# A change to a kernel

A Trainium2 kernel in raw Bass. Each change is traced through the code before it is run; then its result is given, and at the end why.

## The inputs

From the reference program:

~~~python
D_MODEL = 1024
BATCH = 1
SEQ = 512
DEPTH = 1
CTX_LEN = 256
GRID_W = 64
EPS = 1e-6
MIX_WIDTH = D_MODEL
GLA_WIDTH = MIX_WIDTH // 2
DIFF_WIDTH = MIX_WIDTH - GLA_WIDTH
GLA_HEADS = 4
GLA_DV = GLA_WIDTH // GLA_HEADS
GLA_DK = GLA_DV // 2
GLA_QK = GLA_HEADS * GLA_DK
GLA_GATE_RANK = 16
GLA_GATE_NORM = 16.0
GLA_CHUNK = 64
DIFF_HEADS = 4
DIFF_DV = DIFF_WIDTH // DIFF_HEADS
DIFF_DH = DIFF_DV // 2
ROPE_BASE = 10000.0
ROPE_AXIS_DIM = DIFF_DH // 2
Q_BLOCK = 128
FFN_HIDDEN = ((8 * D_MODEL // 3 + 255) // 256) * 256
IN_SIZES = (GLA_QK, GLA_QK, GLA_WIDTH, GLA_WIDTH, 2 * GLA_GATE_RANK, DIFF_WIDTH, DIFF_WIDTH, DIFF_WIDTH)
W_IN_COLS = sum(IN_SIZES)
CHUNK = 64
D_FF = 2816
A_HEADS = 8
A_HEAD_DIM = 64
A_Q_W = A_HEADS * A_HEAD_DIM
IDX_HEADS = 8
IDX_DIM = 64
TOPK_MAX = 256
B_HEADS = 8
QK_NOPE = 64
QK_ROPE = 32
V_DIM = 64
Q_LORA = 384
KV_LORA = 256
B_V_W = B_HEADS * V_DIM
ROPE_THETA = 10000.0
NUM_BUCKETS = 32
MAX_DISTANCE = 128
IN_COLS = sum(IN_SIZES_2)
def setup_inputs(seed=0):
    out = dict(first_inputs(seed))
    for name, value in second_inputs(seed + 1).items():
        if name != "x":
            out[name + "_2"] = value
    return out
def setup_inputs(seed=0):
    import zlib
    import numpy as np
    out = dict(_drawn_inputs(seed))
    spreads = {}
    factors = {'b_mod': 3.929,
     'norm1_g': 8.0,
     'gla_gate_bias': 8.0,
     'gla_norm_g': 8.0,
     'diff_q_norm_g': 8.0,
     'diff_k_norm_g': 8.0,
     'diff_lambda_q': 8.0,
     'diff_lambda_k': 8.0,
     'diff_norm_g': 36.022,
     'norm2_g': 8.0,
     'b_ada_2': 4.072,
     'g_ffn1_2': 8.0,
     'g_mix_2': 7.828,
     'g_cq_2': 8.0,
     'w_uq_2': 3.414,
     'g_ckv_2': 8.0,
     'w_uk_2': 3.861,
     'rel_bias_2': 20.722,
     'g_ffn2_2': 7.447}
    for name, (base, spread) in spreads.items():
        noise = np.random.default_rng([zlib.crc32(name.encode()), seed]).standard_normal(out[name].shape)
        drawn = base * np.exp(spread * noise) if base else spread * noise
        out[name] = __import__('jax').numpy.asarray(drawn.astype(out[name].dtype))
    for name, factor in factors.items():
        out[name] = (out[name] * factor).astype(out[name].dtype)
    return out
~~~

## The kernel

This version passes the check below. Parts that the changes do not touch are left out, as marked.

~~~python
import math
from contextlib import ExitStack
import numpy as np
import concourse.bass as bass
from concourse import mybir
F32 = mybir.dt.float32
F32R = mybir.dt.float32r
BF16 = mybir.dt.bfloat16
I32 = mybir.dt.int32
U32 = mybir.dt.uint32
ALU = mybir.AluOpType
ACT = mybir.ActivationFunctionType
AX = mybir.AxisListType.X
P = 128
D = 1024
KD = D // P
N = 512
NCTX = 256
NALL = NCTX + N
NT, NTC, NTA = N // P, NCTX // P, NALL // P
# ... lines 21 to 23 left out
HEADS = 4
GLA_DK, DV, DIFF_DH = 64, 128, 64
LEVELS = [64, 32, 16, 8, 4, 2, 1]
GRID_W = 64
# ... lines 28 to 70 left out
def build(nc, A):
    ctx = ExitStack()
    sems = {}
    def S(name):
        if name not in sems:
            sems[name] = ctx.enter_context(nc.semaphore(name))
        return sems[name]
# ... lines 78 to 97 left out
    hh = sb("hh", [P, KD, N], F32R)
    lk = [sb(f"lk{i}", [P, 2 * N]) for i in range(2)]
    top[0] -= 2 * 2 * N * 4
    og = sb("og", [P, HEADS, N])
# ... lines 102 to 104 left out
    hl = sb("hl", [P, KD, N], F32R)
# ... lines 106 to 109 left out
    sq = [sb(f"sq{i}", [P, NALL]) for i in range(2)]
    t1 = [sb(f"t1{i}", [P, NALL]) for i in range(2)]
# ... lines 112 to 119 left out
    std = {}
    rs = {}
    for n, w in (("nx", NT), ("nc", NTC), ("nq", 32), ("nk", 48), ("no", 16), ("ng", 16), ("n2", NT), ("nf1", NT),
                 ("nm", NT), ("ncq", NT), ("nckv", NT), ("nf2", NT), ("nfin", NT)):
        std[n], rs[n] = sb(f"std_{n}", [P, w]), sb(f"rs_{n}", [P, w])
# ... lines 125 to 133 left out
    rT = sb("rT", [P, HEADS, N])
    vt = sb("vt", [P, NTA, HEADS * DV])
# ... lines 136 to 174 left out
    states = sb("states", [P, 2, 2, NT + 1, DV])
    qe = sb("qe", [P, 2, 2 * N])
# ... lines 177 to 182 left out
    attnT = sb("attnT", [P, NT, HEADS, P])
    lq = [sb("lq_even", [P, 2 * N]), lq_odd]
# ... lines 185 to 268 left out
    ps = ctx.enter_context(nc.psum_tensor("ps", [P, 8, 512], F32))
    def v(name, a=0, b=None):
        o, w = VEC[name]
        return vec[:, o + a:o + (w if b is None else b)]
    def c(name, a=0, b=None):
        o, w = CST[name]
        return cst[:, o + a:o + (w if b is None else b)]
# ... lines 276 to 278 left out
    ident = c("ident")
    stream = []
    slot_of = []
    after = []
    bank_uses = [0] * 8
# ... lines 284 to 287 left out
    firsts = {}
    def landed(n):
        return S(f"landed{n % RING}"), 16 * (n // RING + 1)
    def spent(n):
        return S(f"spent{n % RING}"), n // RING + 1
    def bank_full(b):
        return S(f"bank_full{b}")
    def bank_empty(b):
        return S(f"bank_empty{b}")
# ... lines 297 to 302 left out
    def claim(pe, b, key, freed=None):
        if bank_freed[b] is not None:
            pe.wait_ge(*bank_freed[b])
        bank_uses[b] += 1
        if freed is None:
            bank_empties[b] += 1
            freed = (bank_empty(b), bank_empties[b])
        bank_freed[b] = freed
        held[key] = (b, bank_uses[b], freed)
# ... lines 312 to 314 left out
    def full(eng, key):
        b, n, _ = held[key]
        eng.wait_ge(bank_full(b), n)
        return b
    def read(eng, key):
        b, _, freed = held[key]
        eng.wait_ge(*freed)
        return b
# ... lines 323 to 335 left out
    def three_passes(pe, out, g, tile, width, rh, rl, first, last):
        hi, lo = halves_of(g)
        wh = hi[:, tile * P:tile * P + width]
        wl = lo[:, tile * P:tile * P + width]
        pairs = ((wh, rh), (wh, rl), (wl, rh))
        for i, (w, r) in enumerate(pairs):
            mm = pe.matmul(out, w, r, start=first and i == 0, stop=last and i == 2)
        return mm
    next_split = [0]
    def split_slots(act, upto):
        while next_split[0] <= upto and next_split[0] < len(slot_of):
            g = next_split[0]
            act.wait_ge(*landed(slot_of[g]))
            before = prior.get(g, g - SPLIT)
            if before is not None and before >= 0:
                act.wait_ge(*after[before])
            act.activation(halves_of(g)[0][:, :], raw[slot_of[g] % RING][:, :], ACT.Copy).then_inc(S("w_hi_ready"), 1)
            next_split[0] += 1
# ... lines 354 to 381 left out
    def modulations(dve, chunks):
        for name, j in chunks:
# ... lines 384 to 386 left out
            done = early_spent(n)[0] if ring == "early" else mod_spent(n)[0]
# ... lines 388 to 423 left out
    def first_modulations_vector(dve):
# ... lines 425 to 427 left out
        bias = v("b_mod", 0, 2 * KD).rearrange("p (q j) -> p q j", q=4)
# ... lines 429 to 434 left out
    def norm_starts(key, chunks, gated=0):
# ... lines 436 to 439 left out
    def norm(key, what, count):
        return S("norm_" + what), norm_base[key][what] + count
    def norm_sum(pe, key, k, chunks, tokens, ba):
# ... lines 443 to 445 left out
        pe.wait_ge(*norm(key, "sq", k + 1))
# ... lines 447 to 450 left out
    def norm_tensor(pe, key, chunks, tokens, ba, bb, first=0):
# ... lines 452 to 455 left out
        pe.wait_ge(*norm(key, "rs", 1))
# ... lines 457 to 459 left out
    def norm_square(act, key, src, k, tokens, ready):
        ready(act, k)
        if k >= 2:
            act.wait_ge(*norm(key, "sq_used", k - 1))
        act.activation(sq[k % 2][:, 0:tokens], src[:, k, :], ACT.Square).then_inc(S("norm_sq"), 1)
    def roots_ahead(act):
        act.activation(root_ahead[:, :], c("eps"), ACT.Sqrt)
    def norm_root(act, key, tokens, width):
        b = full(act, key + "_ss")
        act.activation(std[key][:, :], ps[:, b, 0:tokens:P], ACT.Sqrt, bias=c("eps"), scale=1.0 / width).then_inc(bank_empty(b), 1)
    def norm_high(act, key, k, tokens, hi, shift):
        act.wait_ge(*norm(key, "t1", k + 1))
        act.activation(hi[:, k, :], t1[k % 2][:, 0:tokens], ACT.Identity, bias=shift(k)).then_inc(S("norm_hi"), 1)
    def norm_scalar(act, key, src, chunks, tokens, width, hi, shift, ready, meanwhile=None, between=None):
# ... lines 474 to 477 left out
        act.activation(std[key][:, :], ps[:, b, 0:tokens:P], ACT.Sqrt, bias=c("eps"), scale=1.0 / width).then_inc(bank_empty(b), 1)
# ... lines 479 to 482 left out
        for k in range(chunks):
            act.wait_ge(*norm(key, "t1", k + 1))
            if shift is None:
                act.activation(hi[:, k, :], t1[k % 2][:, 0:tokens], ACT.Copy).then_inc(S("norm_hi"), 1)
            else:
                act.activation(hi[:, k, :], t1[k % 2][:, 0:tokens], ACT.Identity, bias=shift(k)).then_inc(S("norm_hi"), 1)
            if between is not None:
                between(k)
    def norm_vector(dve, key, src, chunks, tokens, gains, hi, lo, shift, out=None):
        read(dve, key + "_ss")
        dve.reciprocal(rs[key][:, :], std[key][:, :]).then_inc(S("norm_rs"), 1)
        b = full(dve, key + "_rs")
        def low(k):
            dve.wait_ge(*norm(key, "hi", k + 1))
            if shift is None:
                dve.tensor_tensor(lo[:, k, :], t1[k % 2][:, 0:tokens], hi[:, k, :].bitcast(F32), ALU.subtract)\
                   .then_inc(S("norm_ready"), 1)
            else:
                dve.scalar_tensor_tensor(out=lo[:, k, :], in0=t1[k % 2][:, 0:tokens], scalar=shift(k),
                                         in1=hi[:, k, :].bitcast(F32), op0=ALU.add, op1=ALU.subtract)\
                   .then_inc(S("norm_ready"), 1)
        for k in range(chunks):
            if k >= 2 and out is None:
                dve.wait_ge(*norm(key, "ready", k - 1))
            to = out[:, k, :] if out is not None else t1[k % 2][:, 0:tokens]
            dve.scalar_tensor_tensor(out=to, in0=src[:, k, :], scalar=gains(k), in1=ps[:, b, 0:tokens],
                                     op0=ALU.mult, op1=ALU.mult).then_inc(S("norm_t1"), 1)
            if k >= 1 and out is None:
                low(k - 1)
        if out is None:
            low(chunks - 1)
    def head_norm_starts(key, gated=0):
# ... lines 515 to 578 stand in the diff
                + [("gd", 0, GD, 32, True)] + [("dv", h, DVC + h * P, P, True) for h in range(HEADS)]
                + [("gk", i, GK + i * P, P, True) for i in range(2)] + [("gv", h, GV + h * P, P, True) for h in range(HEADS)])
    AT_NC, AT_SUMS, AT_TURNS, AT_GATES = 4, 8, 17, 16
    PAIR = 2
    directions = [(d, pc) for d in range(2) for pc in range(2)]
    GATE_SCALE = 1.0 / 16.0
# ... lines 585 to 587 left out
    def projections_tensor(pe):
# ... lines 589 to 600 left out
        g0 = len(slot_of)
# ... lines 602 to 609 left out
        for i, (name, h, col, width, both) in enumerate(chunks_a):
# ... lines 611 to 618 left out
            pe.wait_ge(*spent(slot_of[g]))
            for key, b, rh, rl, tokens, key_norm in ((("x", i), i % 2, hh, hl, N, "nx"), (("c", i), 2 + i % 2, ch, cl, NCTX, "nc"))[:1 + both]:
                claim(pe, b, key)
                for k in range(KD):
                    if key == ("c", AT_SUMS + 2):
                        pe.wait_ge(*norm(key_norm, "ready", k + 1))
# ... lines 625 to 658 left out
    def gates_tensor(pe, i):
        z, pc = directions[i]
# ... lines 661 to 675 left out
        for key, cols in (("gx", slice(NCTX, NALL)), ("gc", slice(0, NCTX))):
# ... lines 677 to 697 left out
    def projections_scalar(act):
        for i, (name, h, col, width, both) in enumerate(chunks_a):
            ctx_to, x_to, func, scale = {
# ... lines 701 to 711 left out
            ins = act.activation(x_to, ps[0:width, b, 0:N], func, scale=scale).then_inc(bank_empty(b), 1)
# ... lines 713 to 776 left out
    pairs = [(h, qt) for h in range(HEADS) for qt in range(NT)]
    flat = ps[:, :, :].rearrange("p b n -> p (b n)")
    def diff_sums(pe, i):
        h, tiles, b, key = i % HEADS, (NT, NTA)[i // HEADS], 6 + i // HEADS, ("nq", "nk")[i // HEADS]
# ... lines 781 to 783 left out
        for t in range(tiles):
            at = 2 * (h * tiles + t)
            mm = pe.matmul(ps[:, b, at:at + 2], t1[i % 2][:, t * P:(t + 1) * P], c("comp"), start=True, stop=True)
        mm.then_inc(bank_full(b) if h == HEADS - 1 else S("diff_sq_used"), 1)
    def diff_square(act, i):
        h, key = i % HEADS, ("dq", "dk")[i // HEADS]
        src, at = (dq, dk)[i // HEADS], chunk_of[(key, h)]
# ... lines 791 to 807 left out
    def diff_turn(pe, i):
        h, key = i // 2, "qk"[i % 2]
# ... lines 810 to 812 left out
        w, src = (rot_k, dk[:, h, NCTX:]) if i % 2 else (rot_q, dq[:, h, :])
# ... lines 814 to 830 left out
    def diff_rotate(dve, i):
        h, key = i // 2, "qk"[i % 2]
        x, gains = (dk[:, h, NCTX:], v("dk_g")) if i % 2 else (dq[:, h, :], gain_dq[:, :])
# ... lines 834 to 852 left out
    def diff_tensor(pe, last_values):
        def scores(parts):
# ... lines 855 to 866 left out
            for a, z in ((0, 512), (512, NALL)):
                for part in parts:
                    (h, qt), comp, r = pairs[part // 2], part % 2, part % 3
                    rows = slice(64 * comp, 64 * comp + 64)
# ... lines 871 to 873 left out
        def turn(u, name, tiles, done):
# ... lines 875 to 877 left out
            for t in tiles:
                at = (t - tiles[0]) * P
                mm = pe.transpose(ps[:, 6, at:at + P], prob[u % 2][:, 0, t * P:(t + 1) * P], ident)
            mm.then_inc(bank_full(6), 1)
        def mix_values(u):
            h, qt = pairs[u]
            claim(pe, 7, ("pv", u), (S("od_ready"), u + 1))
            pe.wait_ge(S("probT_a"), u + 1)
            pe.wait_ge(S("probT_b"), u + 1)
            for t in range(NTA):
                mm = pe.matmul(ps[:, 7, 0:P], dvt[:, t, h * DV:(h + 1) * DV], probT[u % 2][:, t, :], start=(t == 0), stop=(t == NTA - 1))
            mm.then_inc(bank_full(7), 1)
# ... lines 890 to 901 left out
        for b in range(6):
            bank_freed[b] = (S("diff_exp"), max(part for part in range(2 * len(pairs)) if part % 3 == b // 2) + 1)
        head_norm_starts("no")
        norm_next["sq"] = norm_base["no"]["sq"]
        norm_next["rs"] = norm_base["no"]["rs"] + 1
        def head_squares(h):
            if h == 0:
                claim(pe, 5, "no_ss")
            pe.wait_ge(S("od_squared"), h + 1)
            for t in range(NT):
# ... lines 912 to 923 stand in the diff
                full(act, ("tB", u - 2))
            part = 2 * u + comp
            act.wait_ge(S("neg_max"), part + 1)
            o = 1024 * (part % 3)
            act.activation(prob[u % 2][:, comp, :], flat[:, o:o + NALL], ACT.Exp, bias=neg_max[u % 2][:, comp:comp + 1],
                           accum_out=diff_total[:, u, comp:comp + 1]).then_inc(S("diff_exp"), 1)
        def later_tiles(u):
# ... lines 931 to 933 left out
            act.activation(probT[u % 2][:, 4:NTA, :], ps[:, b, 0:2 * P].rearrange("p (t q) -> p t q", t=2), ACT.Copy).then_inc(S("probT_b"), 1)
        def outputs(u):
            h, qt = pairs[u]
            b = full(act, ("pv", u))
            act.activation(od[:, h, qt * P:(qt + 1) * P], ps[:, b, 0:P], ACT.Copy).then_inc(S("od_ready"), 1)
            if qt == NT - 1:
# ... lines 940 to 942 left out
                act.activation(squared[h % 3][:, :], od[:, h, :], ACT.Square).then_inc(S("od_squared"), 1)
# ... lines 944 to 946 left out
        for u in range(len(pairs)):
# ... lines 948 to 957 left out
            if u == 2:
                act.wait_ge(S("cum_ready"), len(directions))
                act.wait_ge(S("cumc_ready"), len(directions))
# ... lines 961 to 968 left out
    def key_decay(act, i):
        d, pc = directions[i]
# ... lines 971 to 978 left out
        for src, t0, tiles in sources:
            mark("edge_step", act.activation(to_edge[:, d, pc, t0:t0 + tiles], src[:, edge], ACT.Copy, scale=GATE_SCALE))
        for src, t0, tiles in sources:
            act.activation(decay[:, d, pc, t0:t0 + tiles], src[:, edge], ACT.Exp, scale=GATE_SCALE).then_inc(S("decay_ready"), 1)
        settle(act, "edge_step")
        for src, t0, tiles in sources:
            for t in range(tiles):
                ins = act.activation(sq[i % 2][:, (t0 + t) * P:(t0 + t + 1) * P], src[:, t * P:(t + 1) * P], ACT.Exp,
                                     bias=to_edge[:, d, pc, t0 + t:t0 + t + 1], scale=-GATE_SCALE)
        ins.then_inc(S("edge_decay"), 1)
    def decayed_keys(dve, i):
        d, pc = directions[i]
# ... lines 991 to 993 left out
    def diff_vector(dve):
# ... lines 995 to 1037 left out
        dve.reciprocal(rs["no"][:, :], std["no"][:, :]).then_inc(S("norm_rs"), 1)
        def low(h):
            dve.wait_ge(*norm("no", "hi", h + 1))
            dve.tensor_tensor(hl[:, 4 + h, :], t1[h % 2][:, 0:N], hh[:, 4 + h, :].bitcast(F32), ALU.subtract)\
               .then_inc(S("norm_ready"), 1)
        for h in range(HEADS):
            b = full(dve, ("no", h))
            if h >= 2:
                dve.wait_ge(*norm("no", "ready", h - 1))
            dve.scalar_tensor_tensor(out=t1[h % 2][:, 0:N], in0=od[:, h, :], scalar=gain_dn[:, :], in1=ps[:, b, :],
                                     op0=ALU.mult, op1=ALU.mult).then_inc(S("norm_t1"), 1)
# ... lines 1049 to 1051 left out
    def running_sums(dve, i):
        d, pc = directions[i]
# ... lines 1054 to 1058 left out
    def running_context(dve, i):
        d, pc = directions[i]
# ... lines 1061 to 1069 left out
    def gla_level(pe, li, banks=range(4)):
        q, k = (lq[li % 2], lk[li % 2]) if li else (gqx[:, :, :].rearrange("p c n -> p (c n)"), gkx[:, :, :].rearrange("p c n -> p (c n)"))
        for b in banks:
            at_bank = b + 4 * (li % 2)
            claim(pe, at_bank, ("level", li, b))
            rows = slice(64 * (b % 2), 64 * (b % 2) + 64)
            for j in range(4):
                at = (j % 2) * N + (2 * (b // 2) + j // 2) * P
                mm = pe.matmul(ps[:, at_bank, j * P:(j + 1) * P], k[rows, at:at + P], q[rows, at:at + P], start=True, stop=True)
            mm.then_inc(bank_full(at_bank), 1)
    def gla_tensor(pe):
        firsts["mix1_diff"] = len(slot_of)
        for pair in range(4):
            new_slot(half_slots(pair, 1))
        def keys_turned(i):
            pe.wait_ge(S("kd_ready"), 2 * (i + 1))
            claim(pe, 4, ("kA", i))
            for t in range(4):
                mm = pe.transpose(ps[:, 4, t * P:(t + 1) * P], sq[i % 2][:, t * P:(t + 1) * P], ident)
            mm.then_inc(bank_full(4), 1)
            b = 5 if i else 7
            claim(pe, b, ("kB", i))
            for t in range(4, NTA):
                mm = pe.transpose(ps[:, b, (t - 4) * P:(t - 3) * P], sq[i % 2][:, t * P:(t + 1) * P], ident)
# ... lines 1094 to 1099 stand in the diff
            for t in range(NT):
                mm = pe.transpose(ps[:, b, t * P:(t + 1) * P], rs["no"][:, h * NT + t:h * NT + t + 1].broadcast_to([P, P]), ident)
            mm.then_inc(bank_full(b), 1)
        for i, (d, pc) in enumerate(directions):
            if i:
                keys_turned(i)
# ... lines 1106 to 1108 left out
            for j in range(0, 5, 2):
                b = (6, 7, 0)[j // 2]
                claim(pe, b, ("u", i, j))
                for o, t in enumerate(u_tiles[d][j:j + 2]):
                    for half in range(2):
                        mm = pe.matmul(ps[64 * half:64 * half + 64, b, o * DV:(o + 1) * DV],
                                       kdT[:, d, t, pc * P + 64 * half:pc * P + 64 * half + 64],
# ... lines 1116 to 1151 stand in the diff
            pe.wait_ge(*spent(slot_of[g]))
        claim(pe, b, ("mix1_diff", m), residual("mix1_diff", m + 1))
        for k in range(4):
            if m == 0:
                pe.wait_ge(*norm("no", "ready", k + 1))
            mm = three_passes(pe, ps[:, b, :], g, 4 * (m % 2) + k, P, hh[:, 4 + k, :], hl[:, 4 + k, :], k == 0, k == 3)
        mm.then_inc(bank_full(b), 1)
        after[g] = (bank_full(b), bank_uses[b])
    def gla_scalar(act):
        def transposed(i):
            d, pc = directions[i]
            b = full(act, ("kA", i))
            act.activation(kdT[:, d, 0:4, pc * P:(pc + 1) * P], ps[:, b, :].rearrange("p (t k) -> p t k", t=4), ACT.Copy)\
               .then_inc(bank_empty(b), 1)
            b = full(act, ("kB", i))
# ... lines 1167 to 1174 stand in the diff
            for b in range(4):
                at_bank = full(act, ("level", li, b))
                read(act, ("level", li - 1, b))
                got = ps[:, at_bank, :].rearrange("p (t h i) -> p t h i", t=2, h=2)
                to = attnT[:, 2 * (b // 2):2 * (b // 2) + 2, b % 2::2, :]
                for block in range(P // s):
                    keys, queries = slice(block * s, block * s + s), slice((block ^ 1) * s, (block ^ 1) * s + s)
                    ins = act.activation(to[keys, :, :, queries], got[keys, :, :, queries], ACT.Copy)
                ins.then_inc(bank_empty(at_bank), 1)
        read(act, "no_ss")
        act.activation(std["no"][:, :], std["no"][:, :], ACT.Sqrt).then_inc(S("no_root"), 1)
        transposed(0)
        for h in range(HEADS):
            act.wait_ge(*norm("no", "t1", h + 1))
            act.activation(hh[:, 4 + h, :], t1[h % 2][:, 0:N], ACT.Copy).then_inc(S("norm_hi"), 1)
# ... lines 1190 to 1194 left out
        split_slots(act, firsts["mix1_diff"] + 3)
        level_decay(1)
        transposed(3)
        for li in range(2, len(LEVELS) + 1):
            level_decay(li)
            if li <= 3:
                blocks(li - 1)
            if li == AT_QE:
# ... lines 1203 to 1213 stand in the diff
        mod_biases(dve, 2 * KD, 6 * KD)
        settle(dve, "cum_ready")
        settle(dve, "cumc_ready")
        def states_of(i):
            d, pc = directions[i]
            dve.wait_ge(S("decay_ready"), 2 * (i + 1))
            for j in range(5):
                b = full(dve, ("u", i, j - j % 2))
                got, to = ps[:, b, (j % 2) * DV:(j % 2 + 1) * DV], states[:, d, pc, NT if j == 0 else j - 1, :]
                if j == 0:
                    ins = dve.tensor_copy(to, got)
                else:
                    ins = dve.scalar_tensor_tensor(out=to, in0=states[:, d, pc, NT if j == 1 else j - 2, :],
                                                   scalar=decay[:, d, pc, u_tiles[d][j]:u_tiles[d][j] + 1],
                                                   in1=got, op0=ALU.mult, op1=ALU.add)
                if j % 2 or j == 4:
                    ins.then_inc(bank_empty(b), 1)
# ... lines 1231 to 1235 left out
        def attention(li):
            mask = ca("levels", li * P, (li + 1) * P).unsqueeze(1).unsqueeze(1).broadcast_to([P, 2, 2, P])
            for b in range(4):
# ... lines 1239 to 1243 left out
                if li == 0:
                    ins = dve.tensor_tensor(to, got, mask, ALU.mult)
                else:
                    ins = dve.copy_predicated(to, mask.bitcast(U32), got)
                ins.then_inc(bank_empty(at_bank), 1)
        def sums(li):
# ... lines 1250 to 1257 left out
            mark("level_sums", dve.tensor_tensor(to_k[:, :, 0, :], mid_f, fw[:, :, 0, :], ALU.subtract))
            mark("level_sums", dve.tensor_tensor(to_k[:, :, 1, :], mid_b, bw[:, :, 1, :], ALU.subtract))
            mark("level_sums", dve.tensor_tensor(to_q[:, :, 0, :], bw[:, :, 0, :], mid_b, ALU.subtract))
            mark("level_sums", dve.tensor_tensor(to_q[:, :, 1, :], fw[:, :, 1, :], mid_f, ALU.subtract))
# ... lines 1262 to 1274 left out
        for li in range(1, len(LEVELS) + 1):
            dve.wait_ge(S("lq_decay"), li)
            dve.tensor_tensor(lq[li % 2][:, :], lq[li % 2][:, :], q, ALU.mult).then_inc(S("lq_ready"), 1)
            if li == 1:
                mixed_chunk(dve, "mix1_diff", mix_gate, KD - 2)
                states_of(len(directions) - 1)
                mixed_chunk(dve, "mix1_diff", mix_gate, KD - 1)
            elif li < len(LEVELS):
                sums(li + 1)
            if li > 3:
                attention(li - 1)
            if li == AT_QE:
                for d in range(2):
# ... lines 1288 to 1294 stand in the diff
            pool.wait_ge(S("lk_decay"), li)
            pool.tensor_tensor(lk[li % 2][:, :], lk[li % 2][:, :], k, ALU.mult).then_inc(S("lk_ready"), 1)
    SUM_LAG = 2
    RESIDUALS = ("mix1_diff", "mix1", "ffn1", "ffn2", "mix2", "ffn3")
    def residual(key, chunks):
# ... lines 1300 to 1314 stand in the diff
            if sums_of is not None and m >= SUM_LAG:
                norm_sum(pe, sums_of, m - SUM_LAG, KD, N, 4)
    def half_mixed_scalar(act, key, g0, squares_of):
        for pair in range(KD // 2):
            full(act, (key, 2 * pair + 1))
            split_slots(act, g0 + pair + 2)
            for m in (2 * pair, 2 * pair + 1):
                norm_square(act, squares_of, xT, m, N, after_chunk(key))
    def mixed_tensor(pe, key, name, rh, rl, parts, sums_of):
# ... lines 1324 to 1338 left out
    def mixed_chunk(dve, key, gate, m):
        b = full(dve, (key, m))
        if key == "mix1":
            dve.wait_ge(*residual("mix1_diff", KD))
# ... lines 1343 to 1353 left out
    def ffn_tensor(pe, key, key_norm, name_in, name_out):
# ... lines 1355 to 1358 left out
        n0, g0 = f["n0"], f["g0"]
# ... lines 1360 to 1362 left out
        def product(j, u, it, peeled=False):
            n, b = n0 + 2 * j + u, 2 * j + u
            g = g0 + 2 * j + u + (0 if peeled else RING)
            pe.wait_ge(spent(n)[0], spent(n)[1] + it)
# ... lines 1367 to 1370 left out
        for u in range(2):
            pe.wait_ge(*spent(n0 + u))
            pe.wait_ge(bank_empty(u), f["empty0"][u])
        for k in range(KD):
            pe.wait_ge(*norm(key_norm, "ready", k + 1))
# ... lines 1376 to 1429 left out
    def ffn_scalar(act, key):
        f = ffns[key]
        n0, g0 = f["n0"], f["g0"]
        split_slots(act, g0 + SPLIT + SPARES - 1)
        assert next_split[0] == g0 + SPLIT + SPARES
        def gated(j, it, at, ahead):
# ... lines 1436 to 1462 left out
    def split_low(pool, n, g, it=0, behind=0):
        hi, lo = halves_of(g)
# ... lines 1465 to 1481 left out
    def ffn_vector(dve, key, gate):
        f = ffns[key]
        act0 = KF * f["i"]
        for i in range(KF):
# ... lines 1486 to 1494 left out
            at = slice(i * N, (i + 1) * N)
# ... lines 1496 to 1697 left out
        turn = c("rot2")[rot_rows, :]
# ... lines 1699 to 1721 left out
        for name, key in (("w_uk_2", "uk"), ("w_uv_2", "uv")):
# ... lines 1723 to 1747 left out
        g0 = second["g_uq"]
# ... lines 1749 to 1812 left out
        def mix_values(p):
            hp, qt = mla_pairs[p]
            for z in range(2):
                read(pe, ("mt", p, z))
            ob = 4 + hp % 2
            if qt == 0:
                claim(pe, ob, ("ob", hp), (S("ob_ready"), hp + 1))
            for t in range(qt + 1):
                for z in range(2):
                    h = 2 * hp + z
                    mm = pe.matmul(ps[64 * z:64 * z + 64, ob, qt * P:(qt + 1) * P], vbt[:, t, h * DH2:(h + 1) * DH2], mpT[p % 2][:, z, t, :],
                                   start=(t == 0), stop=(t == qt))
            mm.then_inc(bank_full(ob) if qt == NT - 1 else S("mla_pv"), 1)
# ... lines 1826 to 1910 left out
    def dsa_tensor(pe):
# ... lines 1912 to 1943 left out
        def mix_values(p):
            qt = p // 4
            for z in range(2):
                read(pe, ("dt", p, z))
            ob = 4 + qt % 2
            if p % 4 == 0:
                claim(pe, ob, ("oa", qt), (S("oa_ready"), 4 * (qt + 1)))
            for t in range(qt + 1):
                for z in range(2):
                    mm = pe.matmul(ps[64 * z:64 * z + 64, ob, (p % 4) * P:(p % 4 + 1) * P], vat[:, t, :], ppT[p % 2][:, z, t, :],
                                   start=(t == 0), stop=(t == qt))
            mm.then_inc(bank_full(ob) if p % 4 == 3 else S("dsa_pv"), 1)
# ... lines 1956 to 1969 left out
    def oa_views(qt, z, half):
        src = ps[64 * z:64 * z + 64, held[("oa", qt)][0], :].rearrange("p (u q c e) -> p c e u q", u=4, c=4, e=2)[:, :, half, :, :]
        rows = slice(64 * half, 64 * half + 64)
        hi, lo = (t[rows, :, qt * P:(qt + 1) * P].rearrange("p c (u y q) -> p c y u q", u=4, y=2)[:, :, z, :, :] for t in (oah, oal))
# ... lines 1974 to 1980 left out
    def dsa_scalar(act):
# ... lines 1982 to 1997 left out
        def outputs(p):
            if p % 4 == 3:
                full(act, ("oa", p // 4))
                for z in range(2):
                    for half in range(2):
                        src, hi, _ = oa_views(p // 4, z, half)
# ... lines 2004 to 2049 left out
    def dsa_vector(dve):
# ... lines 2051 to 2055 left out
        def outputs(p):
            if p % 4 == 3:
                full(dve, ("oa", p // 4))
                for z in range(2):
                    for half in range(2):
                        src, hi, lo = oa_views(p // 4, z, half)
# ... lines 2062 to 2084 left out
    def gated_tensor(pe, x, hi, lo, ready):
        second["g_gated_" + x] = len(slot_of)
        for pair in range(KD // 2):
            for z in range(2):
                m, b = 2 * pair + z, 4 * (pair % 2) + z
                at = IN2["g" + x] + m * P
# ... lines 2091 to 2106 left out
    def gated_scalar(act, x):
        g0 = second["g_gated_" + x]
        for pair in range(KD // 2):
# ... lines 2110 to 2121 left out
            if x == "a":
                for m in (2 * pair, 2 * pair + 1):
                    act.wait_ge(S("y_sum"), m + 1)
                    act.activation(yh[:, m, :], sig[m % 4][:, :], ACT.Copy).then_inc(S("y_hi"), 1)
# ... lines 2126 to 2136 left out
    def gated_vector_a(dve):
        for m in range(KD):
# ... lines 2139 to 2144 left out
            dve.tensor_tensor(yl[:, m, :], sig[m % 4][:, :], yh[:, m, :].bitcast(F32), ALU.subtract).then_inc(S("y_ready"), 1)
# ... lines 2146 to 2159 left out
    def x_shift(at, which=0):
        return lambda k: mod[:, at + k, which:which + 1]
    def after_chunk(key):
        return lambda e, k: e.wait_ge(*residual(key, k + 1))
# ... lines 2164 to 2169 left out
    def _(pe):
# ... lines 2171 to 2174 left out
            norm_sum(pe, "nx", k, KD, N, 4)
        first_modulations_tensor(pe, range(4, KD))
        norm_tensor(pe, "nx", KD, N, 4, 4, KD)
        last_values = projections_tensor(pe)
        diff_tensor(pe, last_values)
        gla_tensor(pe)
# ... lines 2181 to 2187 stand in the diff
        ffn_tensor(pe, "ffn2", "nf1", "w_ffn1_in_2", "w_ffn1_down_2")
        norm_tensor(pe, "nm", KD, N, 4, 5)
        proj2_tensor(pe)
        lora_tensor(pe)
        mla_tensor(pe)
# ... lines 2193 to 2195 left out
        firsts["mix2"] = len(slot_of)
# ... lines 2197 to 2201 left out
    def _(act):
# ... lines 2203 to 2207 left out
        def spares_ahead(key):
            def between(k):
                if k in (3, 5):
                    split_slots(act, ffns[key]["g0"] + SPLIT + (k - 3) // 2)
            return between
        def meanwhile():
            split_slots(act, 1)
            first_modulations_scalar(act)
        def pair_ahead(k):
            if k in (1, 5):
                split_slots(act, PAIR + k // 4)
        norm_scalar(act, "nx", xT, KD, N, D, hh, x_shift(0), x_loaded, meanwhile, pair_ahead)
# ... lines 2220 to 2226 stand in the diff
        norm_scalar(act, "nf1", xT, KD, N, D, hh, of(ada), after_chunk("ffn1"), lambda: split_slots(act, ffns["ffn2"]["g0"] + 1),
                    spares_ahead("ffn2"))
        ffn_scalar(act, "ffn2")
        norm_scalar(act, "nm", xT, KD, N, D, hh, lambda k: ada[:, 24 + k:25 + k], after_chunk("ffn2"),
                    lambda: split_slots(act, second["g_proj"] + 1))
# ... lines 2232 to 2298 left out
        for at, (ring, n) in enumerate(order):
# ... lines 2300 to 2329 left out
def constants():
# ... lines 2331 to 2340 left out
    half = ROPE2 // 2
    turn = np.zeros((P, ROPE2))
# ... lines 2343 to 2359 left out
    at = np.where(axis[:, None] == 0, t // GRID_W, t % GRID_W).astype(np.float32)
# ... lines 2361 to 2374 left out
    for name, src in (("norm1_g", "norm1_g"), ("norm2_g", "norm2_g"), ("g_ffn1", "g_ffn1_2"), ("g_mix", "g_mix_2"), ("g_ffn2", "g_ffn2_2"),
                      ("g_final", "g_final_2"), ("b_mod", "b_mod"), ("b_ada", "b_ada_2"), ("gla_g", "gla_norm_g"),
                      ("dn_g", "diff_norm_g"), ("g_cq", "g_cq_2"), ("g_ckv", "g_ckv_2"), ("gate_b", "gla_gate_bias")):
# ... lines 2378 to 2395 left out
def stream_array(a, stream):
    out = np.zeros((len(stream), P, KD, P), np.float32)
    for n, (name, tiles) in enumerate(stream):
# ... lines 2399 to 2402 left out
        for i, tile in enumerate(tiles):
            source, row, rows, cuts = tile if not name else (name,) + tile
# ... lines 2405 to 2408 left out
def kernel(**inputs):
# ... lines 2410 to 2429 left out
    A["early"] = nc.dram_tensor("early", (N_EARLY * P, D), F32, kind="ExternalInput").ap()
# ... lines 2431 to 2433 left out
~~~

## The check

Each version is built for the chip and then run in the instruction-level simulator with its race detector on. The run must end, and the outputs must be finite and agree with the reference within bounds. A version can fail by a data race, a semaphore race, a deadlock, NaN or inf, wrong values, a read of memory that it has not written, or a refusal by the build. The simulator fills memory that was never written with NaN and refuses most reads of bytes that still belong to an earlier tile.

## Change 1, to the kernel above

~~~diff
--- before.py
+++ after.py
@@ -515,64 +515,6 @@
         norm_starts(key, HEADS, gated)
         norm_next["sq_used"] = norm_base[key]["sq_used"]
         norm_next["rs"] = norm_base[key]["rs"] + HEADS
-    def head_sum(pe, key, h, b):
-        claim(pe, b, (key + "_ss", h))
-        pe.wait_ge(*norm(key, "sq", h + 1))
-        for t in range(NT):
-            mm = pe.matmul(ps[:, b, t * P:(t + 1) * P], sq[h % 2][:, t * P:(t + 1) * P], c("one").broadcast_to([P, P]),
-                           start=True, stop=True)
-        mm.then_inc(bank_full(b), 1)
-    def head_spread(pe, key, h, b):
-        claim(pe, b, (key, h), norm(key, "t1", h + 1))
-        pe.wait_ge(*norm(key, "rs", h + 1))
-        for t in range(NT):
-            mm = pe.transpose(ps[:, b, t * P:(t + 1) * P], rs[key][:, h * NT + t:h * NT + t + 1].broadcast_to([P, P]), ident)
-        mm.then_inc(bank_full(b), 1)
-    def head_norm_scalar(act, key, src, chunk0, ready, final, meanwhile=None, eps=None):
-        for turn in range(HEADS + 2):
-            h = turn
-            if h < HEADS:
-                ready(act, h)
-                act.activation(sq[h % 2][:, 0:N], src[:, h, :], ACT.Square).then_inc(S("norm_sq"), 1)
-            h = turn - 1
-            if 0 <= h < HEADS:
-                b = full(act, (key + "_ss", h))
-                if eps is None:
-                    ins = act.activation(std[key][:, h * NT:(h + 1) * NT], ps[:, b, 0:N:P], ACT.Sqrt, bias=c("eps"), scale=1.0 / DV)
-                else:
-                    for t in range(NT):
-                        at = slice(h * NT + t, h * NT + t + 1)
-                        ins = act.activation(std[key][:, at], ps[:, b, t * P:t * P + 1], ACT.Sqrt, bias=eps[:, at], scale=1.0 / DV)
-                ins.then_inc(bank_empty(b), 1)
-            h = turn - 2
-            if 0 <= h < HEADS:
-                if h == HEADS - 1 and meanwhile is not None:
-                    meanwhile()
-                act.wait_ge(*norm(key, final, h + 1))
-                act.activation(hh[:, chunk0 + h, :], t1[h % 2][:, 0:N], ACT.Copy).then_inc(S("norm_hi"), 1)
-    def head_norm_vector(dve, key, src, chunk0, gains, times, meanwhile=None):
-        def low(h):
-            dve.wait_ge(*norm(key, "hi", h + 1))
-            dve.tensor_tensor(hl[:, chunk0 + h, :], t1[h % 2][:, 0:N], hh[:, chunk0 + h, :].bitcast(F32), ALU.subtract)\
-               .then_inc(S("norm_ready"), 1)
-        for h in range(HEADS):
-            read(dve, (key + "_ss", h))
-            cols = slice(h * NT, (h + 1) * NT)
-            dve.reciprocal(rs[key][:, cols], std[key][:, cols]).then_inc(S("norm_rs"), 1)
-            b = full(dve, (key, h))
-            if h >= 2:
-                dve.wait_ge(*norm(key, "ready", h - 1))
-            dve.scalar_tensor_tensor(out=t1[h % 2][:, 0:N], in0=src[:, h, :], scalar=gains, in1=ps[:, b, :],
-                                     op0=ALU.mult, op1=ALU.mult).then_inc(S("norm_t1"), 1)
-            if times is not None:
-                dve.wait_ge(*norm(key, "t1", h + 1))
-                dve.tensor_tensor(t1[h % 2][:, 0:N], t1[h % 2][:, 0:N], times[:, h, :], ALU.mult)\
-                   .then_inc(S("norm_gated"), 1)
-            if meanwhile is not None:
-                meanwhile(h)
-            if h:
-                low(h - 1)
-        low(HEADS - 1)
     GQ, GK, GV, GR, GD, DQ, DK, DVC = 0, 256, 512, 1024, 1536, 1568, 2080, 2592
     chunks_a = ([("gq", i, GQ + i * P, P, False) for i in range(2)] + [("dq", h, DQ + h * P, P, False) for h in range(HEADS)]
                 + [("gr", h, GR + h * P, P, False) for h in range(HEADS)] + [("dk", h, DK + h * P, P, True) for h in range(HEADS)]
@@ -912,12 +854,10 @@
                 at = 2 * (h * NT + t)
                 mm = pe.matmul(ps[:, 5, at:at + 2], squared[h % 3][:, t * P:(t + 1) * P], c("one").broadcast_to([P, 2]), start=True, stop=True)
             mm.then_inc(bank_full(5) if h == HEADS - 1 else S("od_summed"), 1)
-        for h in range(HEADS - 1):
+        head_squares(0)
+        mix_values(len(pairs) - 1)
+        for h in range(1, HEADS):
             head_squares(h)
-        gla_level(pe, 0, (0, 1))
-        mix_values(len(pairs) - 1)
-        gla_level(pe, 0, (2, 3))
-        head_squares(HEADS - 1)
     def diff_scalar(act, meanwhile):
         def exps(u, comp):
             if u >= 2:
@@ -1094,6 +1034,8 @@
             mm.then_inc(bank_full(b), 1)
         keys_turned(0)
         for h in range(HEADS):
+            if h == 2:
+                gla_level(pe, 0)
             b = (6, 5)[h % 2]
             claim(pe, b, ("no", h), norm("no", "t1", h + 1))
             pe.wait_ge(*norm("no", "rs", 1))
@@ -1116,36 +1058,52 @@
                                        vt[:, t, pc * 256 + half * DV:pc * 256 + (half + 1) * DV], start=True, stop=True)
                 mm.then_inc(bank_full(b), 1)
             mixed_values_chunk(pe, 2 * i + 1)
+        def from_states(pc):
+            for h in (2 * pc, 2 * pc + 1):
+                claim(pe, h, ("og", h))
+            for t in range(NT):
+                for d, at in ((0, t), (1, NT - 1 - t)):
+                    for half in range(2):
+                        rows = slice(64 * half, 64 * half + 64)
+                        pe.matmul(ps[:, 2 * pc + half, t * P:(t + 1) * P], states[rows, d, pc, at, :],
+                                  qe[rows, d, pc * N + t * P:pc * N + (t + 1) * P], start=(t == 0 and d == 0), stop=False,
+                                  skip_group_check=True)
+        def within(h):
+            for t in range(NT):
+                mm = pe.matmul(ps[:, h, t * P:(t + 1) * P], vt[:, NTC + t, h * DV:(h + 1) * DV], attnT[:, t, h, :], start=False,
+                               stop=(t == NT - 1), skip_group_check=True)
+            mm.then_inc(bank_full(h), 1)
+        def output_sums(pair):
+            claim(pe, 4 + pair, ("ng_ss", pair))
+            for h in (2 * pair, 2 * pair + 1):
+                pe.wait_ge(S("og_squared"), h + 1)
+                for t in range(NT):
+                    at = 2 * ((h % 2) * NT + t)
+                    mm = pe.matmul(ps[:, 4 + pair, at:at + 2], sq[h % 2][:, t * P:(t + 1) * P], c("one").broadcast_to([P, 2]), start=True, stop=True)
+            mm.then_inc(bank_full(4 + pair), 1)
         for li in range(1, len(LEVELS) + 1):
+            if li == len(LEVELS):
+                pe.wait_ge(S("qe_ready"), 2)
+                read(pe, ("u", len(directions) - 1, 4))
+                from_states(0)
             pe.wait_ge(S("lq_ready"), li)
             pe.wait_ge(S("lk_ready"), li)
             gla_level(pe, li)
-        pe.wait_ge(S("qe_ready"), 2)
-        read(pe, ("u", len(directions) - 1, 4))
+        from_states(1)
         for b in range(4):
             read(pe, ("level", len(LEVELS), b))
-        head_norm_starts("ng", HEADS)
-        for pc in range(2):
-            for h in (2 * pc, 2 * pc + 1):
-                claim(pe, 4 + h, ("og", h))
-            for t in range(NT):
-                for h in (2 * pc, 2 * pc + 1):
-                    pe.matmul(ps[:, 4 + h, t * P:(t + 1) * P], vt[:, NTC + t, h * DV:(h + 1) * DV], attnT[:, t, h, :], start=True, stop=False)
-                for d, at in ((0, t), (1, NT - 1 - t)):
-                    for half in range(2):
-                        rows = slice(64 * half, 64 * half + 64)
-                        mm = pe.matmul(ps[:, 4 + 2 * pc + half, t * P:(t + 1) * P], states[rows, d, pc, at, :],
-                                       qe[rows, d, pc * N + t * P:pc * N + (t + 1) * P], start=False, stop=(d == 1))
-                        if t == NT - 1 and d == 1:
-                            mm.then_inc(bank_full(4 + 2 * pc + half), 1)
-                if pc and t < 2:
-                    head_sum(pe, "ng", t, t)
-        head_spread(pe, "ng", 0, 2)
-        head_sum(pe, "ng", 2, 0)
-        head_spread(pe, "ng", 1, 3)
-        head_sum(pe, "ng", 3, 1)
-        for h in (HEADS - 2, HEADS - 1):
-            head_spread(pe, "ng", h, 2 + h % 2)
+        within(0)
+        within(1)
+        within(2)
+        output_sums(0)
+        within(3)
+        output_sums(1)
+    def output_spread(pe, h):
+        claim(pe, 6 + h % 2, ("ng", h), (S("og_t"), h + 1))
+        pe.wait_ge(S("og_root"), h // 2 + 1)
+        for t in range(NT):
+            mm = pe.transpose(ps[:, 6 + h % 2, t * P:(t + 1) * P], rs["ng"][:, h * NT + t:h * NT + t + 1].broadcast_to([P, P]), ident)
+        mm.then_inc(bank_full(6 + h % 2), 1)
     def mixed_values_chunk(pe, m):
         g, b = firsts["mix1_diff"] + m // 2, 1 + m % 3
         if m % 2 == 0:
@@ -1167,8 +1125,8 @@
             act.activation(kdT[:, d, 4:NTA, pc * P:(pc + 1) * P], ps[:, b, 0:2 * P].rearrange("p (t k) -> p t k", t=2), ACT.Copy)\
                .then_inc(bank_empty(b), 1)
         def level_decay(li):
-            act.wait_ge(S("level_sums"), 4 * li)
-            for t, done in ((lk[li % 2], "lk_decay"), (lq[li % 2], "lq_decay")):
+            for sums, t, done in ((2, lk[li % 2], "lk_decay"), (4, lq[li % 2], "lq_decay")):
+                act.wait_ge(S("level_sums"), 4 * (li - 1) + sums)
                 act.activation(t[:, :], t[:, :], ACT.Exp, scale=GATE_SCALE).then_inc(S(done), 1)
         def blocks(li):
             s = LEVELS[li - 1]
@@ -1203,11 +1161,27 @@
                 for d in range(2):
                     act.activation(qe[:, d, :], cumx[:, d, :], ACT.Exp, scale=GATE_SCALE).then_inc(S("q_decay"), 1)
         roots_ahead(act)
-        def output(e, h):
-            b = full(e, ("og", h))
-            e.activation(og[:, h, :], ps[:, b, :], ACT.Copy).then_inc(bank_empty(b), 1)
-            read(e, ("og", h))
-        head_norm_scalar(act, "ng", og, 0, output, "gated", lambda: split_slots(act, firsts["mix1"]))
+        split_slots(act, firsts["mix1"] + 1)
+        def output_high(h):
+            act.wait_ge(S("og_t"), h + 1)
+            act.activation(hh[:, h, :], t1[h % 2][:, 0:N], ACT.Copy).then_inc(S("og_hi"), 1)
+        def output_root(pair):
+            b = full(act, ("ng_ss", pair))
+            act.activation(std["ng"][:, 2 * NT * pair:2 * NT * (pair + 1)], ps[:, b, 0:4 * NT:2], ACT.Sqrt, bias=c("eps"), scale=1.0 / DV)\
+               .then_inc(bank_empty(b), 1)
+        for pair in range(2):
+            for h in (2 * pair, 2 * pair + 1):
+                b = full(act, ("og", h))
+                if pair:
+                    full(act, ("ng_ss", 0))
+                act.activation(sq[h % 2][:, 0:N], ps[:, b, :], ACT.Square).then_inc(S("og_squared"), 1)
+            if pair == 0:
+                output_root(0)
+        output_high(0)
+        output_high(1)
+        output_root(1)
+        output_high(2)
+        output_high(3)
     def mix_gate(m):
         return mod[:, 16 + m, 0:1]
     def gla_vector(dve):
@@ -1288,7 +1262,35 @@
                     dve.wait_ge(S("q_decay"), d + 1)
                     dve.tensor_tensor(qe[:, d, :], qe[:, d, :], q, ALU.mult).then_inc(S("qe_ready"), 1)
         attention(len(LEVELS))
-        head_norm_vector(dve, "ng", og, 0, v("gla_g"), rT)
+        def gated_output(h):
+            b = full(dve, ("og", h))
+            dve.scalar_tensor_tensor(out=og[:, h, :], in0=ps[:, b, :], scalar=v("gla_g"), in1=rT[:, h, :], op0=ALU.mult, op1=ALU.mult)\
+               .then_inc(bank_empty(b), 1)
+        def output_roots(pair):
+            read(dve, ("ng_ss", pair))
+            cols = slice(2 * NT * pair, 2 * NT * (pair + 1))
+            dve.reciprocal(rs["ng"][:, cols], std["ng"][:, cols]).then_inc(S("og_root"), 1)
+        def output_scaled(h):
+            b = full(dve, ("ng", h))
+            read(dve, ("og", h))
+            if h >= 2:
+                dve.wait_ge(S("og_ready"), h - 1)
+            dve.tensor_tensor(t1[h % 2][:, 0:N], og[:, h, :], ps[:, b, :], ALU.mult).then_inc(S("og_t"), 1)
+        def output_low(h):
+            dve.wait_ge(S("og_hi"), h + 1)
+            dve.tensor_tensor(hl[:, h, :], t1[h % 2][:, 0:N], hh[:, h, :].bitcast(F32), ALU.subtract).then_inc(S("og_ready"), 1)
+        for h in range(2):
+            gated_output(h)
+        output_roots(0)
+        for h in range(2, HEADS):
+            gated_output(h)
+        for pair in range(2):
+            if pair:
+                output_roots(1)
+            for h in (2 * pair, 2 * pair + 1):
+                output_scaled(h)
+            for h in (2 * pair, 2 * pair + 1):
+                output_low(h)
     def gla_gpsimd(pool):
         k = gkx[:, :, :].rearrange("p c n -> p (c n)")
         for li in range(1, len(LEVELS) + 1):
@@ -1300,15 +1302,28 @@
         return S("residual_ready"), RESIDUALS.index(key) * KD + chunks
     def half_slots(pair, half):
         return ("w_out", [((4 * half + k) * P, P, ((m * P, m * P + P, 0),)) for m in (2 * pair, 2 * pair + 1) for k in range(4)])
-    def half_mixed_tensor(pe, key, half, g0, bank0, ready, sums_of=None):
-        for m in range(KD):
+    def half_mixed_tensor(pe, key, half, g0, bank0, sums_of=None):
+        pe.wait_ge(*spent(slot_of[g0]))
+        output_spread(pe, 0)
+        output_spread(pe, 1)
+        for m in range(2):
+            claim(pe, bank0 + m, (key, m), residual(key, m + 1))
+        for k in range(4):
+            pe.wait_ge(S("og_ready"), k + 1)
+            for m in range(2):
+                mm = three_passes(pe, ps[:, bank0 + m, :], g0, 4 * m + k, P, hh[:, 4 * half + k, :], hl[:, 4 * half + k, :], k == 0, k == 3)
+                if k == 3:
+                    mm.then_inc(bank_full(bank0 + m), 1)
+            if k == 0:
+                output_spread(pe, 2)
+                output_spread(pe, 3)
+        after[g0] = (bank_full(bank0 + 1), bank_uses[bank0 + 1])
+        for m in range(2, KD):
             g, b = g0 + m // 2, bank0 + m % 4
             if m % 2 == 0:
                 pe.wait_ge(*spent(slot_of[g]))
             claim(pe, b, (key, m), residual(key, m + 1))
             for k in range(4):
-                if m == 0:
-                    pe.wait_ge(*norm(ready, "ready", k + 1))
                 mm = three_passes(pe, ps[:, b, :], g, 4 * (m % 2) + k, P, hh[:, 4 * half + k, :], hl[:, 4 * half + k, :], k == 0, k == 3)
             mm.then_inc(bank_full(b), 1)
             after[g] = (bank_full(b), bank_uses[b])
@@ -2181,7 +2196,7 @@
         firsts["mix1"] = len(slot_of)
         for pair in range(4):
             new_slot(half_slots(pair, 0))
-        half_mixed_tensor(pe, "mix1", 0, firsts["mix1"], 0, "ng", "n2")
+        half_mixed_tensor(pe, "mix1", 0, firsts["mix1"], 0, "n2")
         norm_tensor(pe, "n2", KD, N, 4, 5, KD - SUM_LAG)
         ffn_tensor(pe, "ffn1", "n2", "w_ffn_in", "w_ffn_out")
         norm_tensor(pe, "nf1", KD, N, 4, 5)
@@ -2220,7 +2235,6 @@
         projections_scalar(act)
         diff_scalar(act, lambda: split_slots(act, firsts["mix1_diff"] + 1))
         gla_scalar(act)
-        split_slots(act, firsts["mix1"] + 1)
         half_mixed_scalar(act, "mix1", firsts["mix1"], "n2")
         norm_scalar(act, "n2", xT, KD, N, D, hh, x_shift(24), None, None, spares_ahead("ffn1"))
         ffn_scalar(act, "ffn1")
~~~

### Trace

1. The diff, hunk by hunk.
   - The helpers `head_sum`, `head_spread`, `head_norm_scalar` and `head_norm_vector` go.
   - In `diff_tensor`, `gla_level(pe, 0, ...)` leaves. The order becomes `head_squares(0)`, `mix_values(15)`, then `head_squares(1..3)`.
   - In `gla_tensor`, level 0 (banks 0-3) moves to h == 2 of the "no" spreads.
   - The outputs move from banks 4-7 to banks 0-3: `from_states`, `within`, `output_sums` (banks 4, 5) and `output_spread` (banks 6, 7).
   - `level_decay` waits for 2 sums before lk and 4 before lq.
   - ACT and DVE tails use `og_squared`, `og_root`, `og_t`, `og_hi`, `og_ready`, with buffers sq, t1, og, hh, hl, std/rs "ng".
   - `half_mixed_tensor` peels m = 0, 1, and the callers change.

2. Diff tail. `head_squares(0)` claims bank 5 on `diff_exp` and waits `od_squared` 1. It still precedes `mix_values(15)`, so `od_summed` 1 comes before head 3's square into `squared[0]`. `head_squares(3)` waits `od_squared` 4, which needs ("pv", 15), now issued ahead of it. No cycle is visible.

3. Can level 0's move starve anyone? PE now runs keys_turned(0) (banks 4, 7), spreads 0 and 1 (banks 6, 5), level 0 (banks 0-3), then spreads 2 and 3. Level 0 claims banks freed by `diff_exp`. Its reader `attention` is defined inside `gla_vector`, after `diff_vector` has finished its "no" part. Nothing on DVE before spread 2 therefore needs level 0. The next claims of banks 0-3 are ("u", 0, 4) and the mix1_diff chunks, later in both orders. gqx and gkx remain the multiplicands `q` and `k` of every level, so they stay intact.

4. `level_decay`. The marks run to_k, to_k, to_q, to_q. For li = 1 the waits are 2 then 4, for li = 4 they are 14 then 16, for li = 7 they are 26 then 28. DVE is strict FIFO, so value 4(li-1)+2 means both to_k writes are done. The remaining subtractions read fw, bw and mid, not lk, and the in-place Exp on lk touches none of them. The setup lines of `sums` are left out.

5. `from_states(0)` before level 7. Level 6 uses banks 0-3 and level 7 banks 4-7. The claims of 0 and 1 wait for level 6's emptying by DVE `attention(6)`, which runs in DVE's li == 7 trip after `lq_ready` 7. DVE there waits for `lq_decay` 7, from ACT after `sums(7)` of trip 6. None waits for PE's level 7. `qe_ready` 2 comes at AT_QE, whose value is left out; even at 7 it needs level 6 only. The read of ("u", 3, 4) covers the states.

6. Are the written bits right? Bank 0 (pc 0, half 0): t = 0, d = 0 has start, which the Trainium skill's PSUM page says clears the bits of the entire 2 KiB bank on the written quadrants. M is 128, so all four. t = 0, d = 1 adds; t = 1, d = 0 finds clear bits and overwrites; t = 3, d = 1 adds. Then `within(0)` adds with start=False at all four t. Half 1 lands in bank 1 with its own start. Level 7 writes other banks, so nothing clears these bits between. The sum is the old one in another order.

7. `within` needs attnT complete. PE reads ("level", 7, 0..3) first, meaning `attention(7)` ended. Blocks 1 and 2 on ACT finished in earlier trips.

8. og follows `top[0] -= 2 * 2 * N * 4`, 8192 bytes, exactly lk's two tiles. DVE's `gated_output(0)` writes og over lk[0] after full ("og", 0), raised after level 7's matmuls; MATMULs complete in program order. Levels 6 and 7 have thus read lk, and Pool's writes preceded them through `lk_ready`.

9. Two readers of one og bank: ACT squares `ps[:, b, :]` after `full(act, ("og", h))`, and DVE multiplies out of the same bank after `full(dve, ("og", h))`. Nothing orders the two. Only DVE raises bank_empty(h). Two questions follow.
   - Can PE overwrite before ACT has read? mix1 m = 0, 1 come after `output_spread(0)`, which waits `og_root` 1, hence root 0, hence ("ng_ss", 0), hence `og_squared` 2. Banks 2 and 3 are claimed after `og_ready` 4, which needs `og_root` 2 and so `og_squared` 4. Closed.
   - Can the two reads coincide? Yes: at h = 0 both engines may be waiting on bank_full(0). The PSUM page says ScalarE-read with VectorE-read on one bank and quadrant raises a collision on the chip. As a memory race, read against read conflicts over no data. Whether the simulator's bank check counts two reads is not shown by the printed lines. This stays open as the principal risk.

10. Sums. `output_sums(0)` claims bank 4 and waits `og_squared` 1, 2. Columns are 0..14 step 2, and `0:4*NT:2` reads 8 columns into std 0..7. Pair 1 fills 8..15, matching `h * NT + t`. sq[0] is rewritten for h = 2 only after full ("ng_ss", 0). Matmul starts inside bank 4 clear bits, but nothing accumulates there. The operands are the [P, 2] ones form that `head_squares` uses.

11. Progress of the tail.
    - DVE: gated 0, 1, roots(0), gated 2, 3, scaled 0, 1, low 0, 1, roots(1), scaled 2, 3, low 2, 3.
    - ACT: squares 0, 1, root 0, squares 2, 3, high 0, 1, root 1, high 2, 3.
    - PE: within 0-2, sums(0), within(3), sums(1), spreads 0, 1, then k = 0 on `og_ready` 1, spreads 2, 3, k = 1..3.

    roots(0) needs sums(0), which needs only squares 0, 1. Spread 2 needs `og_root` 2, which needs root 1, which needs high 1, fed by `og_t` 2. Its claim of bank 6 needs `og_t` 1. k = 1 needs `og_ready` 2, already before roots(1). No cycle.

12. Buffers. t1[0] is rewritten by scaled(2) after `og_ready` 1, which followed `og_hi` 1. scaled(h) reads og after bank_empty(h). For the first t1 writes, the "no" norm's `low` waited on ACT's last reads. Operands: `gated_output` and `output_scaled` each have one PSUM input, which is legal.

13. Weights. ACT calls `split_slots(mix1 + 1)` before the squares. It may wait for `after` of an earlier slot; SPLIT is left out, but `half_mixed_scalar` splitting g0+2 after full (key, 1) is consistent with SPLIT = 2, giving mix1_diff+3, finished before the levels. `after[g0]` names bank_full(bank0+1), the last matmul of slot g0. PE's wait on spent(g0) precedes the spreads and depends on no later PE work.

14. Counters. "ng" no longer touches any norm_* semaphore: both its increments and its `head_norm_starts` are gone, so n2's base stays consistent. The m = 2 trip starts `norm_sum(k=0)` on bank 4, freed by root 0. n2's square into sq[0] follows full ("mix1", 1), after PE's `output_sums(1)`.

15. Weighing. Data ordering, bits, counts and cycles all close on printed lines. The riskiest new access is ACT's Square of the og bank, which bank_empty does not cover; `pe.wait_ge(S("og_root"), h // 2 + 1)` in `output_spread` and the `og_ready` waits order it before the next write. The unclosed point is a simultaneous ACT and DVE read of one bank, which would be B if it is checked. A pass is the likelier forecast.

Verdict before the run: it passes the check (chance of passing: 77 in 100).

### Result

The version failed with a data race.

~~~text
PsumBankConflict: PSUM bank conflict (core 0): Activation READ(ps) and the earlier DVE READ(ps) both use PSUM bank 0, partitions 0-31, and nothing orders them: the earlier instruction is DVE instruction #349 and engine Activation is only synchronized with DVE instructions through #348.
Prior Instruction I-9918 : DVE TensorScalarPtr wait:S[bank_full0]>=22 out=[dt.float32@og_71_set:[[2048, 128], [1, 512]]] in=[dt.float32@ps_set:[[4096, 128], [1, 512]], dt.float32@vec_86_set+168:[[965, 128], [1, 1]], dt.float32@rT_132_set:[[2048, 128], [1, 512]]] op0=AluOpType.mult reverse0=False op1=AluOpType.mult reverse1=False apply_transpose=False is_tensor_scalar_addr=False is_scalar_tensor_tensor=True is_tensor_tensor_scan=False negate_second_output=False  update:S[bank_empty0]++1
Current Instruction I-7786 : ACT Activation wait:S[bank_full0]>=22 out=[dt.float32@sq0_79_set:[[768, 128], [1, 512]]] in=[dt.float32@ps_set:[[4096, 128], [1, 512]], 0, 1, 0] func=ActivationFunctionType.Square  update:S[og_squared]++1
~~~

## Trying a fix

Step 9 found this, as its question of coinciding reads. I-7786 is ACT's Square and I-9918, DVE's #349, is `gated_output(0)`; both wait only for bank_full0 at 22. Making DVE wait for `og_squared` orders every head's pair and lets bank_empty cover both reads.

~~~diff
--- before.py
+++ after.py
@@ -1265,4 +1265,5 @@
         def gated_output(h):
             b = full(dve, ("og", h))
+            dve.wait_ge(S("og_squared"), h + 1)
             dve.scalar_tensor_tensor(out=og[:, h, :], in0=ps[:, b, :], scalar=v("gla_g"), in1=rT[:, h, :], op0=ALU.mult, op1=ALU.mult)\
                .then_inc(bank_empty(b), 1)
~~~

Each gated product now follows the Square of its own head, so no og bank has two unordered readers. The new wait could close a cycle, but squares 0 and 1 need only PE's outputs, and squares 2 and 3 need `output_sums(0)`, which needs the first two squares and no gated product. The count rises once per head. What remains is a fault later in the tail that this message hid, so a pass is likely. Chance of passing: 86 in 100.

The patched version passed the check.

The run confirms that one wait on `og_squared` closes the conflict and brings no deadlock; the patched version was not run on a chip. That squares 0 and 1 need only PE's outputs passes over `split_slots(act, firsts["mix1"] + 1)`, which ACT runs before them and whose wait depends on the left-out `SPLIT`; the run, which ended, shows that it closes no cycle. The patch cures the fault. It gives up the overlap of the Square and the gated product of one head; different heads may still overlap. By the code, `read(act, ("og", h))` before the Square would order the pair too; no run tested that.

## Why change 1 failed

The PSUM page of the Trainium skill decides the case: two engines on one bank and quadrant at once collide, reads against reads included. A shared wait on PE's matmul gives the two readers no order between themselves.

A chip can meet the fault too: the page reports PSUM_COLLISION, status 1004 and mostly wrong data for overlapping ScalarE and VectorE reads.

The old code was protected because only ACT read the bank, through `e.activation(og[:, h, :], ps[:, b, :], ACT.Copy)`.

The trace in hindsight. Step 9 found the exact pair and said that nothing orders it, then left it open: "As a memory race, read against read conflicts over no data". That sentence is no defence for PSUM, where the PSUM page says colliding readers mostly get wrong data. The check reported the bank conflict as a data race.

Step 15 then treated the point as doubtful and forecast a pass. Its claim that data ordering closes on printed lines is false, since two accesses of one bank stood unordered. The printed code already settled their order: at no head does either engine's read of the og bank wait for the other's read of it, and in the failing version `og_squared` is waited for only by PE in `output_sums`.

The ordering chain in step 9, through `og_root` and `og_ready`, protects the bank from PE's next write. Step 15 cites it rightly for that purpose, but it says nothing about the order between the two readers. The deciding steps that hold include 5, 6, 8, 11 and 12.

To carry over. When a change lets two of TensorE, ScalarE and VectorE access one PSUM bank and quadrant, look for a wait, or a chain of waits, that orders the two accesses, even where they touch different columns. A shared wait on the producer is not one, and two reads collide as a read and a write do.
